# A change to a kernel

A Trainium2 kernel in raw Bass. Each change is traced through the code before it is run; then its result is given, and at the end why.

## The inputs

From the reference program:

~~~python
D_MODEL = 1024
BATCH = 1
SEQ = 256
DEPTH = 1
HEAD_DIM = 64
N_Q_HEADS = D_MODEL // HEAD_DIM
N_KV_HEADS = N_Q_HEADS // 4
Q_PER_KV = N_Q_HEADS // N_KV_HEADS
ATTN_WIDTH = N_Q_HEADS * HEAD_DIM
KV_WIDTH = N_KV_HEADS * HEAD_DIM
WINDOW = 128
ATTN_BLOCK = 128
ROPE_THETA = 10000.0
CONV_WIDTH = D_MODEL
CONV_KERNEL = 3
N_BRANCH = 2
IN_WIDTH = ATTN_WIDTH + 2 * KV_WIDTH + 3 * CONV_WIDTH + N_BRANCH * D_MODEL
N_EXPERTS = 32
TOP_K = 4
D_FF = D_MODEL
SWIGLU_LIMIT = 7.0
SWIGLU_ALPHA = 1.702
MOE_BLOCK = 128
RMS_EPS = 1e-5
kernel_name = "hybrid_swa_shortconv_moe_block"
_drawn_inputs = setup_inputs
def setup_inputs(seed: int = 0) -> dict:
    key = jax.random.key(seed)
    ks = jax.random.split(key, 20)
    f32 = jnp.float32
    nrm = lambda k, shape, s: jax.random.normal(k, shape, f32) * s
    L = DEPTH
    return {
        "x": nrm(ks[0], (BATCH, SEQ, D_MODEL), 1.0),
        "g_mix": 1.0 + nrm(ks[1], (L, D_MODEL), 0.02),
        "w_in": nrm(ks[2], (L, D_MODEL, IN_WIDTH), D_MODEL ** -0.5),
        "b_in": nrm(ks[3], (L, IN_WIDTH), 0.02),
        "sinks": nrm(ks[4], (L, N_Q_HEADS), 0.5),
        "w_conv": nrm(ks[5], (L, CONV_KERNEL, CONV_WIDTH), CONV_KERNEL ** -0.5),
        "w_attn_o": nrm(ks[6], (L, ATTN_WIDTH, D_MODEL), ATTN_WIDTH ** -0.5),
        "w_conv_o": nrm(ks[7], (L, CONV_WIDTH, D_MODEL), CONV_WIDTH ** -0.5),
        "w_out": nrm(ks[8], (L, D_MODEL, D_MODEL), D_MODEL ** -0.5),
        "g_ffn": 1.0 + nrm(ks[9], (L, D_MODEL), 0.02),
        "w_router": nrm(ks[10], (L, D_MODEL, N_EXPERTS), D_MODEL ** -0.5),
        "b_router": nrm(ks[11], (L, N_EXPERTS), 0.01),
        "w_gate": nrm(ks[12], (L, N_EXPERTS, D_MODEL, D_FF), D_MODEL ** -0.5),
        "b_gate": nrm(ks[13], (L, N_EXPERTS, D_FF), 0.02),
        "w_up": nrm(ks[14], (L, N_EXPERTS, D_MODEL, D_FF), D_MODEL ** -0.5),
        "b_up": nrm(ks[15], (L, N_EXPERTS, D_FF), 0.02),
        "w_down": nrm(ks[16], (L, N_EXPERTS, D_FF, D_MODEL), D_FF ** -0.5),
        "b_down": nrm(ks[17], (L, N_EXPERTS, D_MODEL), 0.02),
        "g_final": 1.0 + nrm(ks[18], (D_MODEL,), 0.02),
    }
def setup_inputs(seed=0):
    import zlib
    import numpy as np
    out = dict(_drawn_inputs(seed))
    spreads = {}
    factors = {'sinks': 4.911, 'b_gate': 6.776, 'b_up': 8.0, 'b_down': 6.53, 'g_final': 2.902}
    for name, (base, spread) in spreads.items():
        noise = np.random.default_rng([zlib.crc32(name.encode()), seed]).standard_normal(out[name].shape)
        drawn = base * np.exp(spread * noise) if base else spread * noise
        out[name] = __import__('jax').numpy.asarray(drawn.astype(out[name].dtype))
    for name, factor in factors.items():
        out[name] = (out[name] * factor).astype(out[name].dtype)
    return out
~~~

## The kernel

This version passes the check below. Parts that the changes do not touch are left out, as marked.

~~~python
from contextlib import ExitStack
import concourse.bass as bass
import numpy as np
from concourse import mybir
F32 = mybir.dt.float32
F32R = mybir.dt.float32r
BF16 = mybir.dt.bfloat16
I32 = mybir.dt.int32
U32 = mybir.dt.uint32
ALU = mybir.AluOpType
ACT = mybir.ActivationFunctionType
AX = mybir.AxisListType
P = 128
D = 1024
KB = D // P
T = 256
TT = T // P
HD = 64
NQ = D // HD
NKV = NQ // 4
NE = 32
TOPK = 4
EPS = 1e-5
LIMIT, ALPHA = 7.0, 1.702
CW = 64
# ... lines 26 to 28 left out
NEVER = 999.0
MASKED = -3.0e38
PW = 256
NIN = 6 * NKV + 2
NP1 = NIN + 12
# ... lines 34 to 36 left out
EP = 12
UNROLL = 4
assert EP * UNROLL % RING == 0 and NE % UNROLL == 0
C_ID = 0
C_COL, C_HALF = 128, 129
# ... lines 42 to 61 left out
    half = HD // 2
# ... lines 63 to 72 left out
        self.eng, self.sem, self.n, self.base = eng, sem, 0, 0
    def link(self, ins):
        ins.then_inc(self.sem, 1)
        self.n += 1
        self.eng.wait_ge(self.sem, self.base + self.n)
    def begin_loop(self, i, per_turn):
        self.at, self.per_turn, self.before = self.n, per_turn, self.base
        self.base = self.before + i * per_turn
    def end_loop(self, turns):
        assert self.n - self.at == self.per_turn, (self.n - self.at, self.per_turn)
        self.base = self.before
        self.n = self.at + self.per_turn * turns
def hybrid_block(nc, A, out):
    ctx = ExitStack()
    with ctx:
        def sb(name, shape, dt=F32):
            return ctx.enter_context(nc.sbuf_tensor(name, shape, dt))
        def sem(name):
            return ctx.enter_context(nc.semaphore(name))
        ring_at = -(-nc.sbuf_base // 32) * 32
        ring = sb("ring", [P, RING, KB * PW])
        cst = sb("cst", [P, C_W])
        xres = sb("xres", [P, TT, D])
        normed_at = -(-nc.sbuf_base // 32) * 32
        normed = sb("normed", [P, TT, D])
        ph1_at = -(-nc.sbuf_base // 32) * 32
        h2b = sb("h2b", [P, 3, TT, D], BF16)
        mt_at = -(-nc.sbuf_base // 32) * 32
        mt = sb("mt", [P, KB, T])
        gbc = sb("gbc", [P, D])
# ... lines 103 to 117 stand in the diff
        novt = sb("novt", [P, 1], I32)
        psum = ctx.enter_context(nc.psum_tensor("psum", [P, 8, 512], F32))
# ... lines 120 to 131 left out
        ph1 = nc.alloc_sbuf_tensor_at("ph1", [P, 3072], F32, offset=ph1_at)
        kT = ph1[:, 0:512].rearrange("p (b t) -> p b t", b=2)
# ... lines 134 to 139 stand in the diff
        raw = work[:, 3072:3584].rearrange("p (b t) -> p b t", b=2)
        swp = work[:, 3584:4096].rearrange("p (b t) -> p b t", b=2)
# ... lines 142 to 145 left out
        S = work[:, 256:512]
        xe = work[:, 512:1024].rearrange("p (k c) -> p k c", k=KB)
        gm = work[:, 1024:1536]
        sg = work[:, 1536:2048]
# ... lines 150 to 156 stand in the diff
        top8 = work[:, 4416:4432].rearrange("p (t k) -> p t k", t=TT)
        topf = work[:, 4432:4448].rearrange("p (t k) -> p t k", t=TT)
        topw = work[:, 4448:4456].rearrange("p (t k) -> p t k", t=TT)
        tops = work[:, 4456:4458]
# ... lines 161 to 163 left out
        wT = sb("wT", [NE, T])
# ... lines 165 to 168 left out
        posO = work[:, 4608:4608 + TT * NJ].rearrange("p (t j) -> p t j", t=TT)
        wgtO = work[:, 4608 + 2 * NJ:4608 + 4 * NJ].rearrange("p (t j) -> p t j", t=TT)
        eid = sb("eid", [1, NJ], I32)
# ... lines 172 to 178 stand in the diff
        bias_full = [sem("bias_full0"), sem("bias_full1")]
        dve_step, act_step, pool_step = sem("dve_step"), sem("act_step"), sem("pool_step")
        ssq_ready, ms_ready, rstd_ready, normed_ready = (sem("ssq_ready"), sem("ms_ready"), sem("rstd_ready"),
                                                         sem("normed_ready"))
        par_turned, par_ready, x_turned, hT_ready = sem("par_turned"), sem("par_ready"), sem("x_turned"), sem("hT_ready")
# ... lines 184 to 192 left out
        cc_ready, u_ready, vcur_ready = sem("cc_ready"), sem("u_ready"), sem("vcur_ready")
        z_ready, gates_ready = sem("z_ready"), sem("gates_ready")
        scores_ready, max_ready, p_ready, exp_ready = (sem("scores_ready"), sem("max_ready"), sem("p_ready"),
# ... lines 196 to 202 stand in the diff
        nov_ready, wgt_ready, wT_turned, wT_ready = (sem("nov_ready"), sem("wgt_ready"), sem("wT_turned"),
# ... lines 204 to 214 stand in the diff
        experts = [A[n].rearrange("l e (k p) n -> (l e) p k n", p=P) for n in ("w_up", "w_gate", "w_down")]
        KCOL, VCOL = D // PW, D // PW + 1
        first = (D + 512) // PW
# ... lines 218 to 225 left out
        def _(sp):
# ... lines 227 to 233 left out
            for t in range(TT):
                sp.dma_start(xres[:, t, :], A["x"][0, t * P:(t + 1) * P, :]).then_inc(x_in, 16)
# ... lines 236 to 241 stand in the diff
            def slot_split(n):
                sp.wait_ge(wL0_ready, n + (1 - RING1))
                sp.wait_ge(wL1_ready, n + (1 - RING1))
# ... lines 245 to 287 left out
            sp.wait_ge(nov_ready, 1)
            nov = sp.value_load(novt[0:1, 0:1], min_val=0, max_val=NJ)
# ... lines 290 to 303 stand in the diff
                return psum[:, b, lo:lo + n]
            def project_T(b, n, par, src, wait=None):
# ... lines 306 to 315 left out
            def project(b, n, par, src):
# ... lines 317 to 319 left out
                for t in range(TT):
                    for k in range(KB):
                        for x, w in ((low, wH), (high, wH), (high, wL)):
                            mm = pe.matmul(bank(b, t * PW, PW).rearrange("p (m n) -> p m n", m=2),
# ... lines 324 to 338 stand in the diff
                    mm = pe.matmul(bank(3 + k // 2, (k % 2) * T + t * P, P), xres[:, t, k * P:(k + 1) * P],
                                   diag[:, t, :], start=True, stop=True)
# ... lines 341 to 345 left out
            with pe.Fori(0, NKV) as i:
# ... lines 347 to 377 left out
                for kb in range(2):
                    for h in range(2):
                        mm = pe.matmul(o[64 * h:64 * h + 64, :, 1, :], vcur[:, kb, :],
                                       pT[:, 4 + 2 * h + kb:4 + 2 * h + kb + 5:4, :], start=(kb == 0), stop=(kb == 1),
                                       tile_position=(0, 64 * h))
# ... lines 383 to 388 stand in the diff
                    if n >= NIN + 3:
                        pe.wait_ge(branch_read, n - NIN - 2)
# ... lines 391 to 396 left out
            pe.wait_ge(merged_ready, NKV)
            for i in range(NKV):
                if i == 3:
# ... lines 400 to 414 stand in the diff
            pe.matmul(bank(7, 96, NE), one16, Mb[:, 0, :], start=True, stop=False)
# ... lines 416 to 421 stand in the diff
                    for t in range(TT):
                        for part in range(3):
                            mm = pe.matmul(bank(6, k * CW, CW), h2b[:, part, t, k * P:(k + 1) * P], G[:, t, :],
                                           start=(t == 0 and part == 0), stop=(t == TT - 1 and part == 2))
                mm.then_inc(gathered, 1)
            def wide(b, src, c, first_r, uses, bias):
# ... lines 428 to 433 left out
                for r in range(first_r, first_r + 4):
# ... lines 435 to 437 left out
                    for k2 in range(2):
                        k = 2 * (r % 4) + k2
                        for h in range(2):
                            mm = pe.matmul(psum[64 * h:64 * h + 64, b, :], src[:, k, :], w[:, k2, h * 512:(h + 1) * 512],
# ... lines 442 to 456 stand in the diff
                    tr = pe.transpose(bank(4, t * P, P), Gw[:, t, :, :].rearrange("p h c -> p (h c)"), ident)
                tr.then_inc(S_turned, 1)
            def turn_act(j):
                pe.wait_ge(act_ready, j + 1)
# ... lines 461 to 497 stand in the diff
                for t in range(TT):
                    pe.transpose(psum[0:NE, 6, t * P:(t + 1) * P], pos[:, t, 0:NE], ident)
# ... lines 500 to 509 left out
                for t in range(TT):
                    pe.matmul(bank(6, 352 + (2 + t) * NJ, NJ), posT[:, t * P:(t + 1) * P], ovE, start=True, stop=False)
                    mm = pe.matmul(bank(6, 352 + (2 + t) * NJ, NJ), ones[0:NE, :], ovK, start=False, stop=True)
                mm.then_inc(ov_pe, 1)
# ... lines 514 to 529 stand in the diff
                for t in range(TT):
                    nc.scalar.activation(normed[:, t, :], xres[:, t, :], ACT.Square,
                                         accum_out=small[:, col + t:col + t + 1]).then_inc(ssq_ready, 1)
# ... lines 533 to 543 left out
            def split_high(n, s, uses, par, fresh=False):
                act_e.wait_ge(slot_full[s], uses)
                for m in range(2):
                    if not fresh:
                        act_e.wait_ge(blocks_done, n * 2 + (m - 3))
                    nc.scalar.copy(wH[:, par, m, :, :],
                                   ring[:, s, :].rearrange("p (k n) -> p k n", k=KB)[:, :, m * P:(m + 1) * P],
                                   ).then_inc(wH_ready, 1)
            def split_high_in_turn(i, c):
                split_high(i * 6 + (2 + c), (2 + c) % RING1, i * 32 + 16 * ((2 + c) // RING1 + 1), c % 2)
# ... lines 554 to 562 left out
            for b in range(2):
# ... lines 564 to 569 stand in the diff
                a = 64 * (kv % 2)
# ... lines 571 to 577 stand in the diff
                    ins = nc.scalar.activation(raw[:, b, :], psum[:, 2, b * T:(b + 1) * T], ACT.Identity,
                                               bias=bT[:, bass.ds(i * 2 + b, 1)])
# ... lines 580 to 613 left out
                act_e.wait_ge(o_ready, i + 1)
# ... lines 615 to 641 stand in the diff
            def take_act(j):
                act_e.wait_ge(act_turned, j + 1)
                nc.scalar.copy(aT.rearrange("p (h b) c -> p b h c", h=2),
                               psum[:, 5, :].rearrange("p (b h c) -> p b h c", b=4, h=2)).then_inc(aT_ready, 1)
            def take_y(used):
                act_e.wait_ge(weights_used, used)
                nc.scalar.copy(ysb, psum[:, 7, :]).then_inc(ysb_ready, 1)
# ... lines 649 to 675 stand in the diff
            steps = Steps(dve, dve_step)
            def ms(col):
                v.tensor_scalar(small[:, col + 2:col + 4], small[:, col:col + 2], 1.0 / D, EPS, ALU.mult,
                                ALU.add).then_inc(ms_ready, 1)
# ... lines 680 to 689 left out
            def split_low(n, par):
# ... lines 691 to 693 left out
                v.tensor_tensor(wL[:, p2, 1, :, :], ring[:, s, :].rearrange("p (k n) -> p k n", k=KB)[:, :, P:2 * P],
                                wH[:, p2, 1, :, :].bitcast(F32), ALU.subtract).then_inc(wL1_ready, 1)
# ... lines 696 to 703 stand in the diff
            dve.wait_ge(rstd_ready, 1)
            for t in range(TT):
# ... lines 706 to 712 stand in the diff
                v.scalar_tensor_tensor(hL[:, k, :], psum[:, 3 + k // 2, (k % 2) * T:(k % 2 + 1) * T], g1T[:, k:k + 1],
                                       hH[:, k, :].bitcast(F32), ALU.mult, ALU.subtract).then_inc(hT_ready, 1)
# ... lines 715 to 717 left out
            dve.wait_ge(cst_in, 32)
# ... lines 719 to 724 stand in the diff
                            ALU.add).then_inc(bank6_read, 1)
            with dve.Fori(0, NKV) as i:
# ... lines 727 to 749 left out
                for b in range(2):
                    ins = v.scalar_tensor_tensor(u[:, b, 2:T + 2], psum[:, 1, b * T:(b + 1) * T],
# ... lines 752 to 755 left out
                for tap in range(3):
                    for b in range(2):
# ... lines 758 to 760 left out
                        else:
                            ins = v.scalar_tensor_tensor(ycv[:, b, :], u[:, b, tap:tap + T], w, ycv[:, b, :], ALU.mult, ALU.add)
# ... lines 763 to 769 left out
                for b in range(2):
                    ins = v.scalar_tensor_tensor(ycv[:, b, :],
# ... lines 772 to 786 left out
            for gate in (gc, ga):
                for i in range(NKV):
# ... lines 789 to 798 left out
                    v.tensor_tensor(raw, part.rearrange("p (m t) -> p m t", m=2), gc[:, 2 * i:2 * i + 2, :],
                                    ALU.add).then_inc(msum_ready, 1)
# ... lines 801 to 809 stand in the diff
                dve.wait_ge(blocks_done, 2 * (n + 1))
# ... lines 811 to 825 stand in the diff
            v.tensor_tensor(topw, top8[:, :, 0:TOPK], top8[:, :, 0:1].broadcast_to([P, TT, TOPK]),
                            ALU.subtract).then_inc(shifted_ready, 1)
# ... lines 828 to 831 left out
            for t in range(TT):
                ins = v.tensor_tensor(onehot[:, t], count_up[:, 0:NE].unsqueeze(1).broadcast_to([P, TOPK, NE]),
                                      topf[:, t, 0:TOPK].unsqueeze(2).broadcast_to([P, TOPK, NE]), ALU.is_equal)
            steps.link(ins)
            for t in range(TT):
# ... lines 837 to 860 stand in the diff
            def one_hot_weights(j, table, weights, at):
# ... lines 862 to 865 left out
            def swiglu(j, used):
# ... lines 867 to 874 left out
                v.tensor_tensor(act, uc, sg, ALU.mult).then_inc(act_ready, 1)
# ... lines 876 to 897 stand in the diff
                v.tensor_copy(posT, psum[0:NE, 6, 0:T])
# ... lines 899 to 916 left out
                dve.wait_ge(ov_dve, 3)
# ... lines 918 to 946 stand in the diff
            def split_low(n, s, par):
# ... lines 948 to 952 left out
            with pool.Fori(0, NKV) as i:
                for c in range(1, 7):
# ... lines 955 to 958 left out
                    if c == 5:
                        pool.wait_ge(zH_ready, i + 1)
                        g.tensor_tensor(zL[:, bass.ds(i * 2, 2), :], ycv, zH[:, bass.ds(i * 2, 2), :].bitcast(F32),
# ... lines 962 to 975 stand in the diff
    import concourse.bacc as _bacc
# ... lines 977 to 988 left out
~~~

## The check

Each version is built for the chip and then run in the instruction-level simulator with its race detector on. The run must end, and the outputs must be finite and agree with the reference within bounds. A version can fail by a data race, a semaphore race, a deadlock, NaN or inf, wrong values, a read of memory that it has not written, or a refusal by the build. The simulator fills memory that was never written with NaN and refuses most reads of bytes that still belong to an earlier tile.

## Change 1, to the kernel above

~~~diff
--- before.py
+++ after.py
@@ -103,15 +103,15 @@
         wr = sb("wr", [P, KB, NE])
         brow = sb("brow", [33, 2 * D])
         work = sb("work", [P, 5120])
-        params = sb("params", [84, P])
-        parT = sb("parT", [P, 84])
+        params = sb("params", [92, P])
+        parT = sb("parT", [P, 92])
         snk = sb("snk", [P, NQ])
         brt = sb("brt", [P, NE])
         small = sb("small", [P, 64])
         G = sb("G", [P, TT, CW], BF16)
         tri16 = sb("tri16", [P, 2 * P], BF16)
-        pos = sb("pos", [P, TT, NE + 1])
-        wgt = sb("wgt", [P, TT, NE + 1])
+        pos = sb("pos", [P, TT, NE])
+        wgt = sb("wgt", [P, TT, NE])
         Mf = sb("Mf", [P, TT, NE])
         Mb = sb("Mb", [P, TT, NE], BF16)
         cnt = sb("cnt", [P, NE])
@@ -134,6 +134,7 @@
         V = ph1[:, 512:1024].rearrange("p (a c) -> p a c", a=TT)
         vcur = ph1[:, 1024:1152].rearrange("p (a c) -> p a c", a=TT)
         q = ph1[:, 1152:1664].rearrange("p (b t) -> p b t", b=2)
+        xT = ph1[:, 0:2048].rearrange("p (k t) -> p k t", k=KB)
         diag = work[:, 0:2 * P].rearrange("p (t c) -> p t c", t=TT)
         sm = work[:, 0:1536]
         pT = work[:, 1536:3072].rearrange("p (n q) -> p n q", q=P)
@@ -150,7 +151,8 @@
         uc = work[:, 2048:2560]
         act = work[:, 2560:3072]
         aT = work[:, 3072:3584].rearrange("p (k c) -> p k c", k=KB)
-        bdn = work[0:NE, 2560:3584]
+        bdn = mt[0:NE, 0:4, :].rearrange("e k t -> e (k t)")
+        G0 = work[:, 1024:1152].rearrange("p (t c) -> p t c", t=TT)
         ysb = work[:, 3584:4096]
         onehot = work[:, 4096:4352].rearrange("p (t k e) -> p t k e", t=TT, k=TOPK)
         lg = work[:, 4352:4416].rearrange("p (t e) -> p t e", t=TT)
@@ -172,7 +174,7 @@
         ident, tri, ones = cst[:, C_ID:C_ID + P], cst[:, C_TRI:C_TRI + P], cst[:, C_ONE:C_ONE + P]
         iota = cst[:, C_IOTA:C_IOTA + CW]
         count_up = cst[:, C_UP:C_UP + CW]
-        g1T, bT, wcT = parT[:, 0:8], parT[:, 8:60], parT[:, 60:84]
+        g1T, bT, wcT, g2T = parT[:, 0:8], parT[:, 8:60], parT[:, 60:84], parT[:, 84:92]
         slot_full = [sem(f"slot_full{s}") for s in range(RING)]
         weights_used = sem("weights_used")
         x_in, par_in, cst_in, small_in = sem("x_in"), sem("par_in"), sem("cst_in"), sem("small_in")
@@ -196,7 +198,8 @@
                                                        sem("exp_ready"))
         pT_turned, pT_ready, o_ready = sem("pT_turned"), sem("pT_ready"), sem("o_ready")
         branch_read, merged_ready, x1_ready = sem("branch_read"), sem("merged_ready"), sem("x1_ready")
-        h2T_turned, h2T_ready, logits_ready = sem("h2T_turned"), sem("h2T_ready"), sem("logits_ready")
+        xT_turned, xT_ready, logits_ready = sem("xT_turned"), sem("xT_ready"), sem("logits_ready")
+        wr_ready, xn_ready = sem("wr_ready"), sem("xn_ready")
         part_ready, rest_ready = sem("part_ready"), sem("rest_ready")
         shifted_ready, topexp_ready, M_ready, ranks_ready = (sem("shifted_ready"), sem("topexp_ready"),
                                                              sem("M_ready"), sem("ranks_ready"))
@@ -204,11 +207,12 @@
                                                      sem("wT_ready"))
         G_ready, Gw_ready, gathered, xe_ready = sem("G_ready"), sem("Gw_ready"), sem("gathered"), sem("xe_ready")
         gmin_ready, sig_ready, act_ready = sem("gmin_ready"), sem("sig_ready"), sem("act_ready")
-        act_turned, aT_ready, S_turned, S_ready, ysb_ready, scattered = (
-            sem("act_turned"), sem("aT_ready"), sem("S_turned"), sem("S_ready"), sem("ysb_ready"), sem("scattered"))
+        act_turned, aT_ready, S_turned, S_ready, ysb_ready, sums_ready = (
+            sem("act_turned"), sem("aT_ready"), sem("S_turned"), sem("S_ready"), sem("ysb_ready"), sem("sums_ready"))
         ov_pe, ov_dve = sem("ov_pe"), sem("ov_dve")
         bdn_in = sem("bdn_in")
-        gfin_in, x2_ready, out_ready, out_done = sem("gfin_in"), sem("x2_ready"), sem("out_ready"), sem("out_done")
+        gfin_in, out_ready, last_ready, out_done = sem("gfin_in"), sem("out_ready"), sem("last_ready"), sem("out_done")
+        scaled_ready, last_ssq_ready = sem("scaled_ready"), sem("last_ssq_ready")
         def pieces(w):
             return w.rearrange("(k p) n -> p k n", p=P)
         w_in, w_ao, w_co, w_o = (pieces(A[n][0]) for n in ("w_in", "w_attn_o", "w_conv_o", "w_out"))
@@ -236,6 +240,7 @@
             sp.dma_start(params[0:8, :], A["g_mix"][0].rearrange("(r c) -> r c", c=P)).then_inc(par_in, 16)
             sp.dma_start(params[8:60, :], A["b_in"][0].rearrange("(r c) -> r c", c=P)).then_inc(par_in, 16)
             sp.dma_start(params[60:84, :], A["w_conv"][0].rearrange("j (r c) -> (j r) c", c=P)).then_inc(par_in, 16)
+            sp.dma_start(params[84:92, :], A["g_ffn"][0].rearrange("(r c) -> r c", c=P)).then_inc(par_in, 16)
             load1(0, w_in[:, :, KCOL * PW:(KCOL + 1) * PW])
             load1(1, w_in[:, :, VCOL * PW:(VCOL + 1) * PW])
             load1(2, w_in[:, :, 0:PW])
@@ -290,14 +295,16 @@
             with sp.If(nov > 0):
                 sp.wait_ge(ov_dve, 3)
                 with sp.Fori(0, nov) as j:
-                    sp.wait_ge(scattered, j + (NE + 1))
+                    sp.wait_ge(weights_used, j * EP + NE * EP)
                     e = sp.value_load(eid[0:1, bass.ds(j, 1)], min_val=0, max_val=NE - 1)
                     load_bias(e, 0)
                     for r in range(EP):
                         load_piece(e, 0, r)
+            sp.wait_ge(out_ready, 1)
+            sp.dma_start(out[0, 0:P, :], normed[:, 0, :]).then_inc(out_done, 16)
             sp.wait_ge(out_ready, 2)
-            sp.dma_start(out[0].rearrange("(t p) d -> p t d", p=P), normed[:, :, :]).then_inc(out_done, 16)
-            sp.wait_ge(out_done, 16)
+            sp.dma_start(out[0, P:2 * P, 0:512], normed[:, 1, 0:512]).then_inc(out_done, 16)
+            sp.wait_ge(out_done, 48)
         @block.tensor
         def _(pe):
             def bank(b, lo=0, n=512):
@@ -324,15 +331,9 @@
                                            x[:, k, t * P:(t + 1) * P], w[:, par, :, k, :],
                                            start=(k == 0 and x is low), stop=(k == KB - 1 and w is wL))
                 mm.then_inc(blocks_done, 2)
-            def turn_normed(done):
-                for k in range(KB):
-                    for t in range(TT):
-                        tr = pe.transpose(bank(3 + k // 2, (k % 2) * T + t * P, P), normed[:, t, k * P:(k + 1) * P], ident)
-                    if k % 2:
-                        tr.then_inc(done, 1)
             pe.wait_ge(cst_in, 16)
-            pe.wait_ge(par_in, 48)
-            pe.transpose(bank(7, 0, 84), params[:, :], ident[0:84, 0:84]).then_inc(par_turned, 1)
+            pe.wait_ge(par_in, 64)
+            pe.transpose(bank(7, 0, 92), params[:, :], ident[0:92, 0:92]).then_inc(par_turned, 1)
             pe.wait_ge(diag_ready, 1)
             for k in range(KB):
                 for t in range(TT):
@@ -383,6 +384,26 @@
                 mm.then_inc(o_ready, 1)
                 pe.wait_ge(z_ready, i + 1)
                 pe.wait_ge(gates_ready, i * 2 + 2)
+            def turn_x(i):
+                pe.wait_ge(x1_ready, i + 1)
+                for k in range(2 * i, 2 * i + 2):
+                    for t in range(TT):
+                        tr = pe.transpose(bank(3 + i, (k % 2) * T + t * P, P), xres[:, t, k * P:(k + 1) * P], ident)
+                tr.then_inc(xT_turned, 1)
+            def route(i):
+                if i == 0:
+                    pe.wait_ge(wr_ready, 1)
+                pe.wait_ge(xT_ready, i + 1)
+                for t in range(TT):
+                    for k in range(2 * i, 2 * i + 2):
+                        mm = pe.matmul(bank(7, t * NE, NE), xT[:, k, t * P:(t + 1) * P], wr[:, k, :],
+                                       start=(k == 0), stop=(k == KB - 1), skip_group_check=True)
+                if i == 3:
+                    mm.then_inc(logits_ready, 1)
+            def seed(t, h):
+                pe.wait_ge(x1_ready, 3 + h)
+                pe.matmul(bank(2 * t + h), ident, xres[:, t, h * 512:(h + 1) * 512], start=True, stop=False,
+                          skip_group_check=True)
             n = NIN
             for src in ((zH, zL), (aH, aL)):
                 for i in range(NKV):
@@ -400,15 +421,17 @@
                     pe.wait_ge(x1_ready, 1)
                 project(n % 3, n, n % 2, (mH, mL))
                 n += 1
-            pe.wait_ge(normed_ready, 2)
-            turn_normed(h2T_turned)
-            pe.wait_ge(small_in, 16 * 5)
-            pe.wait_ge(h2T_ready, 4)
-            for t in range(TT):
-                for k in range(KB):
-                    mm = pe.matmul(bank(7, t * NE, NE), mt[:, k, t * P:(t + 1) * P], wr[:, k, :],
-                                   start=(k == 0), stop=(k == KB - 1))
-            mm.then_inc(logits_ready, 1)
+                if i >= 2:
+                    route(i - 2)
+                if i >= 1:
+                    turn_x(i - 1)
+            turn_x(3)
+            route(2)
+            seed(0, 0)
+            route(3)
+            seed(1, 0)
+            seed(0, 1)
+            seed(1, 1)
             pe.wait_ge(M_ready, 1)
             one16, tr16 = tri16[:, P:2 * P], tri16[:, 0:P]
             pe.matmul(bank(7, 64, NE), tr16, Mb[:, 0, :], start=True, stop=True)
@@ -416,6 +439,14 @@
             pe.matmul(bank(7, 96, NE), tr16, Mb[:, 1, :], start=False, stop=True)
             pe.matmul(bank(7, 128, NE), one16, Mb[:, 0, :], start=True, stop=False)
             pe.matmul(bank(7, 128, NE), one16, Mb[:, 1, :], start=False, stop=True).then_inc(ranks_ready, 1)
+            def gather_first():
+                pe.wait_ge(normed_ready, 2)
+                pe.wait_ge(G_ready, 1)
+                for k in range(KB):
+                    for t in range(TT):
+                        mm = pe.matmul(bank(6, k * CW, CW), normed[:, t, k * P:(k + 1) * P], G0[:, t, :],
+                                       start=(t == 0), stop=(t == TT - 1))
+                mm.then_inc(gathered, 1)
             def gather(nth):
                 pe.wait_ge(G_ready, nth + 1)
                 for k in range(KB):
@@ -442,15 +473,16 @@
                                            start=(bias is None and k == 0), stop=(k == KB - 1),
                                            tile_position=(0, 64 * h))
                     mm.then_inc(weights_used, 1)
-            def scatter(nth, chunk):
-                pe.wait_ge(ysb_ready, chunk + 1)
-                pe.wait_ge(S_ready, chunk + 1)
+            def scatter(nth, last=False):
+                pe.wait_ge(ysb_ready, nth)
+                pe.wait_ge(S_ready, nth)
                 for t in range(TT):
                     for h in range(2):
                         mm = pe.matmul(bank(2 * t + h), S[64 * h:64 * h + 64, t * P:(t + 1) * P],
                                        ysb[64 * h:64 * h + 64, :], start=False, stop=False, skip_group_check=True,
                                        tile_position=(64 * h, 0))
-                mm.then_inc(scattered, 1)
+                        if last:
+                            mm.then_inc(sums_ready, 1)
             def turn_weights(j):
                 pe.wait_ge(Gw_ready, j + 1)
                 for t in range(TT):
@@ -461,37 +493,46 @@
                 for b in range(4):
                     tr = pe.transpose(bank(5, b * P, P), act[:, b * P:(b + 1) * P], ident)
                 tr.then_inc(act_turned, 1)
-            pe.wait_ge(part_ready, 3)
-            pe.wait_ge(h2T_ready, 4)
-            gather(0)
-            pe.wait_ge(wgt_ready, 1)
-            for t in range(TT):
-                tr = pe.transpose(psum[0:NE, 5, t * P:(t + 1) * P], wgt[:, t, 0:NE], ident)
-            tr.then_inc(wT_turned, 1)
-            pe.wait_ge(wT_ready, 1)
-            pe.wait_ge(bdn_in, 16)
-            pe.wait_ge(x1_ready, NKV)
-            for t in range(TT):
-                for h in range(2):
-                    pe.matmul(bank(2 * t + h), wT[:, t * P:(t + 1) * P], bdn[:, h * 512:(h + 1) * 512], start=True,
-                              stop=False, skip_group_check=True)
-            with pe.Fori(0, NE // UNROLL) as it:
+            def add_routed_b_down():
+                pe.wait_ge(wT_ready, 1)
+                pe.wait_ge(bdn_in, 16)
+                for t in range(TT):
+                    for h in range(2):
+                        pe.matmul(bank(2 * t + h), wT[:, t * P:(t + 1) * P], bdn[:, h * 512:(h + 1) * 512], start=False,
+                                  stop=False, skip_group_check=True)
+            def turn(it, first=False, last=False):
                 def uses(s, p):
                     return it * (16 * UNROLL * EP // RING) + 16 * (uses1(s) + p // RING + 1)
                 for c in range(UNROLL):
                     j = it * UNROLL + c
                     pe.wait_ge(bias_full[c % 2], it * (32 * UNROLL // 2) + 32 * (c // 2 + 1))
                     pe.wait_ge(xe_ready, j + 1)
-                    pe.wait_ge(S_ready, j + 1)
+                    if last and c == UNROLL - 1:
+                        pe.wait_ge(wgt_ready, 1)
+                        for t in range(TT):
+                            tr = pe.transpose(psum[0:NE, 6, t * P:(t + 1) * P], wgt[:, t, :], ident)
+                        tr.then_inc(wT_turned, 1)
+                    if not (first and c == 0):
+                        pe.wait_ge(S_ready, j)
                     wide(4, xe, c, 0, uses, (c % 2, 0))
+                    if last and c == UNROLL - 1:
+                        add_routed_b_down()
                     wide(5, xe, c, 4, uses, (c % 2, 1))
-                    scatter(j, j)
-                    gather(j + 1)
+                    if not (first and c == 0):
+                        scatter(j)
+                    if not (last and c == UNROLL - 1):
+                        if first and c == 0:
+                            pe.wait_ge(part_ready, 3)
+                        gather(j + 1)
                     turn_act(j)
                     turn_weights(j)
                     pe.wait_ge(aT_ready, j + 1)
                     wide(7, aT, c, 8, uses, None)
-            scatter(NE, NE)
+            gather_first()
+            turn(0, first=True)
+            with pe.Fori(1, NE // UNROLL - 1) as it:
+                turn(it)
+            turn(NE // UNROLL - 1, last=True)
             pe.wait_ge(nov_ready, 1)
             nov = pe.value_load(novt[0:1, 0:1], min_val=0, max_val=NJ)
             with pe.If(nov > 0):
@@ -514,16 +555,18 @@
                 with pe.Fori(0, nov) as j:
                     def uses(s, p):
                         return j * 16 + 16 * (uses1(s) + NE * EP // RING + 1)
-                    gather(j + (NE + 1))
+                    gather(j + NE)
                     pe.wait_ge(bias_full[0], j * 32 + 32 * (NE // 2 + 1))
-                    pe.wait_ge(xe_ready, j + (NE + 2))
+                    pe.wait_ge(xe_ready, j + (NE + 1))
+                    pe.wait_ge(S_ready, j + NE)
                     wide(4, xe, 0, 0, uses, (0, 0))
                     wide(5, xe, 0, 4, uses, (0, 1))
+                    scatter(j + NE)
                     turn_act(j + NE)
                     turn_weights(j + NE)
                     pe.wait_ge(aT_ready, j + (NE + 1))
                     wide(7, aT, 0, 8, uses, None)
-                    scatter(j + (NE + 1), j + (NE + 1))
+            scatter(nov + NE, last=True)
         @block.scalar
         def _(act_e):
             def square_sums(col):
@@ -564,6 +607,7 @@
                 ins = nc.scalar.activation(raw[:, b, :], psum[:, 7, b * T:(b + 1) * T], ACT.Identity,
                                            bias=bT[:, 2 * KCOL + b:2 * KCOL + b + 1])
             ins.then_inc(raw_ready, 1)
+            split_high(3, 0, 32, 1)
             act_e.wait_ge(kz_ready, 1)
             act_e.wait_ge(rotated, 1)
             for kv in range(NKV):
@@ -571,7 +615,6 @@
                 for h in range(2):
                     nc.scalar.copy(kz[64 * h:64 * h + 64, kv, h, :], kT[a:a + 64, kv // 2, :]).then_inc(kz_ready, 1)
             with act_e.Fori(0, NKV) as i:
-                split_high_in_turn(i, 1)
                 act_e.wait_ge(blocks_done, i * 12 + 6)
                 act_e.wait_ge(rotated, i + 1)
                 for b in range(2):
@@ -615,27 +658,36 @@
                 nc.scalar.copy(aH[:, bass.ds(i * 2, 2), :].rearrange("p m t -> p (m t)"),
                                psum[:, 6, :]).then_inc(aH_ready, 1)
                 act_e.wait_ge(u_ready, i + 1)
+                split_high_in_turn(i, 7)
+            def take_x(i):
+                act_e.wait_ge(xT_turned, i + 1)
+                nc.scalar.copy(xT[:, 2 * i:2 * i + 2, :].rearrange("p k t -> p (k t)"), psum[:, 3 + i, :]).then_inc(xT_ready, 1)
             for n in range(NIN, NP1):
-                if n + 1 < NP1:
+                if NIN < n < NP1 - 1:
                     split_high(n + 1, (n + 1) % RING1, 16 * ((n + 1) // RING1 + 1), (n + 1) % 2)
                 i = n - NIN - NKV
                 if 0 <= i < NKV:
                     act_e.wait_ge(msum_ready, i + 1)
                     nc.scalar.copy(mH[:, 2 * i:2 * i + 2, :], raw).then_inc(mH_ready, 1)
-            act_e.wait_ge(merged_ready, NKV)
+                i = n - NIN - 2 * NKV
+                if i >= 0:
+                    if i:
+                        take_x(i - 1)
+                    act_e.wait_ge(x1_ready, i + 1)
+                    act_e.wait_ge(ssq_ready, TT * (i + 1))
+                    for t in range(TT):
+                        nc.scalar.activation(ph1[:, 2048 + t * PW:2048 + (t + 1) * PW], xres[:, t, i * PW:(i + 1) * PW],
+                                             ACT.Square, accum_out=small[:, 8 + 4 * t + i:9 + 4 * t + i],
+                                             ).then_inc(ssq_ready, 1)
             act_e.dma_start(bdn, A["b_down"][0]).then_inc(bdn_in, 16)
-            act_e.wait_ge(x1_ready, NKV)
-            square_sums(6)
+            act_e.wait_ge(rstd_ready, 2)
+            nc.scalar.activation(normed[:, 1, :], xres[:, 1, :], ACT.Copy, scale=small[:, 21:22]).then_inc(xn_ready, 1)
+            act_e.wait_ge(shifted_ready, 1)
+            nc.scalar.activation(topw, topw, ACT.Exp).then_inc(topexp_ready, 1)
             act_e.wait_ge(normed_ready, 2)
-            for b in range(4):
-                act_e.wait_ge(h2T_turned, b + 1)
-                nc.scalar.copy(mt[:, 2 * b:2 * b + 2, :].rearrange("p k t -> p (k t)"), psum[:, 3 + b, :]).then_inc(h2T_ready, 1)
+            act_e.wait_ge(logits_ready, 1)
             nc.scalar.copy(h2b[:, 0, :, :], normed[:, :, :]).then_inc(part_ready, 1)
             act_e.dma_start(gbc[:, :], A["g_final"].rearrange("(a d) -> a d", a=1).partition_broadcast(P)).then_inc(gfin_in, 16)
-            act_e.wait_ge(shifted_ready, 1)
-            nc.scalar.activation(topw, topw, ACT.Exp).then_inc(topexp_ready, 1)
-            act_e.wait_ge(rest_ready, 1)
-            nc.scalar.copy(h2b[:, 1, :, :], normed[:, :, :]).then_inc(part_ready, 1)
             def take_gathered(nth):
                 act_e.wait_ge(gathered, nth + 1)
                 nc.scalar.copy(xe.rearrange("p k c -> p (k c)"), psum[:, 6, :]).then_inc(xe_ready, 1)
@@ -649,27 +701,44 @@
             def squash(j):
                 act_e.wait_ge(gmin_ready, j + 1)
                 nc.scalar.activation(sg, gm, ACT.Sigmoid, scale=ALPHA).then_inc(sig_ready, 1)
-            act_e.wait_ge(ysb_ready, 1)
-            take_gathered(0)
-            act_e.wait_ge(wT_turned, 1)
-            nc.scalar.copy(wT[:, :], psum[0:NE, 5, 0:256]).then_inc(wT_ready, 1)
-            with act_e.Fori(0, NE // UNROLL) as it:
+            def turn(it, last=False):
                 for c in range(UNROLL):
                     j = it * UNROLL + c
+                    if last and c == UNROLL - 1:
+                        act_e.wait_ge(wT_turned, 1)
+                        nc.scalar.copy(wT[:, :], psum[0:NE, 6, 0:T]).then_inc(wT_ready, 1)
                     squash(j)
-                    take_gathered(j + 1)
+                    if last and c == UNROLL - 1:
+                        nc.scalar.activation(small[:, 63:64], cst[:, C_HALF:C_HALF + 1], ACT.Square)
+                    else:
+                        take_gathered(j + 1)
                     take_act(j)
                     take_y(it * (UNROLL * EP) + (c + 1) * EP)
+            take_gathered(0)
+            act_e.wait_ge(rest_ready, 1)
+            nc.scalar.copy(h2b[:, 1, :, :], normed[:, :, :]).then_inc(part_ready, 1)
+            turn(0)
+            with act_e.Fori(1, NE // UNROLL - 1) as it:
+                turn(it)
+            turn(NE // UNROLL - 1, last=True)
             act_e.wait_ge(nov_ready, 1)
             nov = act_e.value_load(novt[0:1, 0:1], min_val=0, max_val=NJ)
             with act_e.If(nov > 0):
                 with act_e.Fori(0, nov) as j:
-                    take_gathered(j + (NE + 1))
+                    take_gathered(j + NE)
                     squash(j + NE)
                     take_act(j + NE)
                     take_y(j * EP + (NE + 1) * EP)
-            act_e.wait_ge(x2_ready, 1)
-            square_sums(48)
+            act_e.wait_ge(part_ready, 3)
+            for nth, (lo, n) in enumerate(((0, 2), (2, 1), (3, 1))):
+                act_e.wait_ge(sums_ready, lo + n)
+                nc.scalar.activation(ph1[:, lo * 512:(lo + n) * 512], psum[:, lo:lo + n, :].rearrange("p b n -> p (b n)"),
+                                     ACT.Square, accum_out=small[:, 48 + nth:49 + nth]).then_inc(last_ssq_ready, 1)
+            act_e.wait_ge(scaled_ready, 4)
+            act_e.wait_ge(rstd_ready, 4)
+            nc.scalar.activation(normed[:, 1, 512:], normed[:, 1, 512:], ACT.Copy, scale=small[:, 55:56]).then_inc(last_ready, 1)
+            act_e.wait_ge(last_ready, 1)
+            act_e.dma_start(out[0, P:2 * P, 512:D], normed[:, 1, 512:]).then_inc(out_done, 16)
         @block.vector
         def _(dve):
             v = nc.vector
@@ -696,8 +765,6 @@
             def split_low_in_turn(i, c):
                 split_low(i * 6 + (2 + c), (2 + c, c % 2))
             v.memset(u[:, :, 0:2], 0.0)
-            v.memset(pos[:, :, NE:NE + 1], NEVER)
-            v.memset(wgt[:, :, NE:NE + 1], 0.0)
             dve.wait_ge(cst_in, 16)
             dve.wait_ge(ssq_ready, 2)
             ms(0)
@@ -706,7 +773,7 @@
                 ins = v.tensor_scalar(diag[:, t, :], ident, small[:, 4 + t:5 + t], None, ALU.mult)
             ins.then_inc(diag_ready, 1)
             dve.wait_ge(par_turned, 1)
-            v.tensor_copy(parT[:, :], psum[:, 7, 0:84]).then_inc(par_ready, 1)
+            v.tensor_copy(parT[:, :], psum[:, 7, 0:92]).then_inc(par_ready, 1)
             dve.wait_ge(par_ready, 1)
             for k in range(KB):
                 dve.wait_ge(hH_ready, 2 * (k // 2) + 2)
@@ -719,6 +786,8 @@
             steps.link(v.tensor_copy(tri16[:, :], cst[:, C_TRI:C_TRI + 2 * P]))
             dve.wait_ge(raw_ready, 1)
             rotate(kT)
+            dve.wait_ge(small_in, 16 * 5)
+            v.tensor_tensor(wr[:, :, :], wr[:, :, :], g2T.unsqueeze(2).broadcast_to([P, KB, NE]), ALU.mult).then_inc(wr_ready, 1)
             dve.wait_ge(blocks_done, 4)
             dve.wait_ge(small_in, 16 * 5)
             v.tensor_tensor(V, psum[:, 6, :].rearrange("p (t c) -> p t c", t=TT), bv.unsqueeze(1).broadcast_to([P, TT, PW]),
@@ -801,9 +870,6 @@
                     dve.wait_ge(mH_ready, i + 1)
                     v.tensor_tensor(mL[:, 2 * i:2 * i + 2, :], raw, mH[:, 2 * i:2 * i + 2, :].bitcast(F32),
                                     ALU.subtract).then_inc(merged_ready, 1)
-            dve.wait_ge(merged_ready, NKV)
-            v.memset(S, 0.0).then_inc(S_ready, 1)
-            v.memset(ysb, 0.0).then_inc(ysb_ready, 1)
             for i in range(NKV):
                 if n + 1 < NP1:
                     split_low(n + 1, None)
@@ -811,15 +877,19 @@
                 xs = xres[:, :, i * PW:(i + 1) * PW]
                 v.tensor_tensor(xs, psum[:, n % 3, :].rearrange("p (t c) -> p t c", t=TT), xs, ALU.add).then_inc(x1_ready, 1)
                 n += 1
-            dve.wait_ge(ssq_ready, 4)
-            ms(6)
+            dve.wait_ge(ssq_ready, 2 + TT * NKV)
+            steps.link(v.tensor_reduce(small[:, 16:18], small[:, 8:16].rearrange("p (t i) -> p t i", t=TT), AX.X, ALU.add))
+            ms(16)
+            dve.wait_ge(xT_turned, 4)
+            v.tensor_copy(xT[:, 6:8, :].rearrange("p k t -> p (k t)"), psum[:, 6, :]).then_inc(xT_ready, 1)
             dve.wait_ge(rstd_ready, 2)
+            v.scalar_tensor_tensor(normed[:, 0, :], xres[:, 0, :], small[:, 20:21], gbc[:, :], ALU.mult,
+                                   ALU.mult).then_inc(normed_ready, 1)
+            dve.wait_ge(logits_ready, 1)
             for t in range(TT):
-                v.scalar_tensor_tensor(normed[:, t, :], xres[:, t, :], small[:, 10 + t:11 + t], gbc[:, :], ALU.mult,
-                                       ALU.mult).then_inc(normed_ready, 1)
-            dve.wait_ge(logits_ready, 1)
-            steps.link(v.tensor_tensor(lg, psum[:, 7, 0:2 * NE].rearrange("p (t e) -> p t e", t=TT),
-                                       brt[:, :].unsqueeze(1).broadcast_to([P, TT, NE]), ALU.add))
+                ins = v.scalar_tensor_tensor(lg[:, t, :], psum[:, 7, t * NE:(t + 1) * NE], small[:, 20 + t:21 + t], brt[:, :],
+                                             ALU.mult, ALU.add)
+            steps.link(ins)
             for t in range(TT):
                 ins = v.max(top8[:, t, :], lg[:, t, :])
             steps.link(ins)
@@ -837,24 +907,12 @@
                 ins = v.tensor_reduce(Mf[:, t, :], onehot[:, t].rearrange("p k e -> p e k"), AX.X, ALU.add)
             steps.link(ins)
             v.tensor_copy(Mb[:, :, :], Mf[:, :, :]).then_inc(M_ready, 1)
-            dve.wait_ge(topexp_ready, 1)
-            steps.link(v.tensor_reduce(tops, topw, AX.X, ALU.add))
-            steps.link(v.reciprocal(tops, tops))
-            steps.link(v.tensor_tensor(topw, topw, tops.unsqueeze(2).broadcast_to([P, TT, TOPK]), ALU.mult))
-            for t in range(TT):
-                ins = v.tensor_tensor(onehot[:, t], onehot[:, t], topw[:, t, :].unsqueeze(2).broadcast_to([P, TOPK, NE]),
-                                      ALU.mult)
-            steps.link(ins)
-            for t in range(TT):
-                ins = v.tensor_reduce(wgt[:, t, 0:NE], onehot[:, t].rearrange("p k e -> p e k"), AX.X, ALU.add)
-            ins.then_inc(wgt_ready, 1)
             dve.wait_ge(ranks_ready, 1)
             steps.link(v.scalar_tensor_tensor(pos[:, :, 0:NE], psum[:, 7, 64:128].rearrange("p (t e) -> p t e", t=TT),
                                               -NEVER, Mf[:, :, :], ALU.add, ALU.mult))
             steps.link(v.tensor_scalar(pos[:, :, 0:NE], pos[:, :, 0:NE], NEVER, None, ALU.add))
             def one_hot(nth, table, at):
-                if not isinstance(nth, int):
-                    dve.wait_ge(gathered, nth)
+                dve.wait_ge(gathered, nth)
                 for t in range(TT):
                     ins = v.tensor_scalar(G[:, t, :], iota, table[:, t, at], None, ALU.is_equal)
                 ins.then_inc(G_ready, 1)
@@ -876,22 +934,41 @@
             def take_weights(j):
                 dve.wait_ge(S_turned, j + 1)
                 v.tensor_copy(S, psum[:, 4, 0:256]).then_inc(S_ready, 1)
-            one_hot(0, pos, slice(0, 1))
+            for t in range(TT):
+                ins = v.tensor_scalar(G0[:, t, :], iota, pos[:, t, 0:1], None, ALU.is_equal)
+            ins.then_inc(G_ready, 1)
+            dve.wait_ge(topexp_ready, 1)
+            steps.link(v.tensor_reduce(tops, topw, AX.X, ALU.add))
+            steps.link(v.reciprocal(tops, tops))
+            steps.link(v.tensor_tensor(topw, topw, tops.unsqueeze(2).broadcast_to([P, TT, TOPK]), ALU.mult))
+            for t in range(TT):
+                ins = v.tensor_tensor(onehot[:, t], onehot[:, t], topw[:, t, :].unsqueeze(2).broadcast_to([P, TOPK, NE]),
+                                      ALU.mult)
+            steps.link(ins)
+            for t in range(TT):
+                ins = v.tensor_reduce(wgt[:, t, :], onehot[:, t].rearrange("p k e -> p e k"), AX.X, ALU.add)
+            ins.then_inc(wgt_ready, 1)
             steps.link(v.tensor_copy(cnt[:, :], psum[:, 7, 128:128 + NE]))
             for k in range(NK):
                 ins = v.tensor_scalar(more[:, k * NE:(k + 1) * NE], cnt[:, :], float((k + 1) * CAP), None, ALU.is_gt)
             steps.link(ins)
             steps.link(v.tensor_reduce(small[:, 54:55], more[:, :], AX.X, ALU.add))
             v.tensor_copy(novt[:, :], small[:, 54:55]).then_inc(nov_ready, 1)
-            with dve.Fori(0, NE // UNROLL) as it:
-                steps.begin_loop(it, UNROLL)
+            dve.wait_ge(wgt_ready, 1)
+            def turn(it, last=False):
                 for c in range(UNROLL):
                     j = it * UNROLL + c
                     one_hot_weights(j, pos, wgt, bass.ds(j, 1))
-                    one_hot(j + 1, pos, bass.ds(j + 1, 1))
+                    if not (last and c == UNROLL - 1):
+                        one_hot(j + 1, pos, bass.ds(j + 1, 1))
                     swiglu(j, it * (UNROLL * EP) + c * EP)
                     take_weights(j)
-                steps.end_loop(NE // UNROLL)
+            turn(0)
+            with dve.Fori(1, NE // UNROLL - 1) as it:
+                steps.begin_loop(it - 1, UNROLL)
+                turn(it)
+                steps.end_loop(NE // UNROLL - 2)
+            turn(NE // UNROLL - 1, last=True)
             nov = dve.value_load(novt[0:1, 0:1], min_val=0, max_val=NJ)
             with dve.If(nov > 0):
                 dve.wait_ge(ov_pe, 1)
@@ -918,29 +995,39 @@
                 at0 = steps.n
                 with dve.Fori(0, nov) as j:
                     steps.begin_loop(j, 1)
-                    one_hot(j + (NE + 1), posO, bass.ds(j, 1))
+                    one_hot(j + NE, posO, bass.ds(j, 1))
                     one_hot_weights(j + NE, posO, wgtO, bass.ds(j, 1))
                     swiglu(j + NE, j * EP + NE * EP)
                     take_weights(j + NE)
                     steps.base = steps.before
-            dve.wait_ge(scattered, nov + (NE + 1))
-            for t in range(TT):
-                ins = v.tensor_tensor(xres[:, t, :], psum[:, 2 * t:2 * t + 2, :].rearrange("p h n -> p (h n)"), xres[:, t, :], ALU.add)
-            ins.then_inc(x2_ready, 1)
-            dve.wait_ge(ssq_ready, 6)
-            ms(48)
+            dve.wait_ge(gfin_in, 16)
+            dve.wait_ge(part_ready, 3)
+            def scale(b):
+                dve.wait_ge(sums_ready, b + 1)
+                t, half = b // 2, slice(b % 2 * 512, (b % 2 + 1) * 512)
+                v.tensor_tensor(normed[:, t, half], psum[:, b, :], gbc[:, half], ALU.mult).then_inc(scaled_ready, 1)
+            scale(0)
+            scale(1)
+            dve.wait_ge(last_ssq_ready, 1)
+            v.tensor_scalar(small[:, 52:53], small[:, 48:49], 1.0 / D, EPS, ALU.mult, ALU.add).then_inc(ms_ready, 1)
+            scale(2)
             dve.wait_ge(rstd_ready, 3)
-            dve.wait_ge(gfin_in, 16)
-            for t in range(TT):
-                v.scalar_tensor_tensor(normed[:, t, :], xres[:, t, :], small[:, 52 + t:53 + t], gbc[:, :], ALU.mult,
-                                       ALU.mult).then_inc(out_ready, 1)
+            dve.wait_ge(scaled_ready, 2)
+            v.tensor_scalar(normed[:, 0, :], normed[:, 0, :], small[:, 54:55], None, ALU.mult).then_inc(out_ready, 1)
+            scale(3)
+            dve.wait_ge(last_ssq_ready, 3)
+            steps.link(v.tensor_tensor(small[:, 51:52], small[:, 49:50], small[:, 50:51], ALU.add))
+            v.tensor_scalar(small[:, 53:54], small[:, 51:52], 1.0 / D, EPS, ALU.mult, ALU.add).then_inc(ms_ready, 1)
+            dve.wait_ge(rstd_ready, 4)
+            dve.wait_ge(scaled_ready, 3)
+            v.tensor_scalar(normed[:, 1, 0:512], normed[:, 1, 0:512], small[:, 55:56], None, ALU.mult).then_inc(out_ready, 1)
         @block.gpsimd
         def _(pool):
             g = nc.gpsimd
-            def rstd(nth, col):
+            def rstd(nth, col, n=2):
                 pool.wait_ge(ms_ready, nth)
-                g.tensor_tensor(small[:, col + 4:col + 6], small[:, col + 2:col + 4],
-                                cst[:, C_HALF:C_HALF + 1].broadcast_to([P, 2]), ALU.pow).then_inc(rstd_ready, 1)
+                g.tensor_tensor(small[:, col + 4:col + 4 + n], small[:, col + 2:col + 2 + n],
+                                cst[:, C_HALF:C_HALF + 1].broadcast_to([P, n]), ALU.pow).then_inc(rstd_ready, 1)
             g.memset(kz, 0.0).then_inc(kz_ready, 1)
             pool.wait_ge(cst_in, 16)
             rstd(1, 0)
@@ -962,14 +1049,17 @@
                                         ALU.subtract).then_inc(zL_ready, 1)
             for n in range(NIN + 1, NP1):
                 split_low(n, n % RING1, n % 2)
-            rstd(2, 6)
+            rstd(2, 16)
+            pool.wait_ge(xn_ready, 1)
+            g.tensor_tensor(normed[:, 1, :], normed[:, 1, :], gbc[:, :], ALU.mult).then_inc(normed_ready, 1)
             pool.wait_ge(part_ready, 1)
-            pool.wait_ge(h2T_turned, 4)
+            pool.wait_ge(gathered, 1)
             g.tensor_tensor(normed[:, :, :], normed[:, :, :], h2b[:, 0, :, :], ALU.subtract).then_inc(rest_ready, 1)
             pool.wait_ge(part_ready, 2)
             pool.wait_ge(rest_ready, 1)
             g.tensor_tensor(h2b[:, 2, :, :], normed[:, :, :], h2b[:, 1, :, :], ALU.subtract).then_inc(part_ready, 1)
-            rstd(3, 48)
+            rstd(3, 50, 1)
+            rstd(4, 51, 1)
 _INS = ["x", "g_mix", "w_in", "b_in", "sinks", "w_conv", "w_attn_o", "w_conv_o", "w_out", "g_ffn", "w_router", "b_router",
         "w_gate", "b_gate", "w_up", "b_up", "w_down", "b_down", "g_final"]
 def kernel(**inputs):
~~~

### Trace

1. The diff, in order.
 - Allocations: `params`/`parT` go from 84 to 92. `pos` and `wgt` lose a column.
 - Views: `xT` is ph1[0:2048], `bdn` moves to mt, `G0` is work[1024:1152], and `g2T` is added.
 - Semaphores: out go h2T_turned, h2T_ready, scattered and x2_ready. In come xT_turned, xT_ready, wr_ready, xn_ready, sums_ready, last_ready, scaled_ready and last_ssq_ready.
 - SP: g_ffn goes into params[84:92], the overflow loads wait on weights_used, and the output is sent in parts.
 - PE: `turn_normed` goes. `turn_x` (banks 3 to 6), `route` (bank 7), `seed` (banks 0 to 3) and `gather_first` (bank 6) come. Scatter runs one expert late, and the expert loop is peeled at both ends.
 - ACT: split 3 is hoisted, squares are taken per slice, the wT copy moves to bank 6, and the final squares are read from PSUM.
 - DVE: wr is scaled, sums go to small[16:22], the weights come later, and the final scaling is done in quarters.
 - Pool: half of normed, and rstd 3 and 4.

2. Space and parameters. `params` still costs 512 B per partition, `parT` gains 32 B, and pos and wgt lose 8 B each. The PE waits par_in 64 for four DMAs, and 8+52+24+8 = 92 rows match `bank(7, 0, 92)`. g2T is copied before `par_ready`. The wr product waits `small_in` 80, and `route(0)` waits `wr_ready`. This closes.

3. Does the hoisted split match its index? The old turn i, c=1 was block 6i+3, slot 0, count 32i+32. The hoisted call is (3, 0, 32, 1). The call at the end of turn i is c=7: block 6i+9, slot 9%3=0 with RING1=3 (which the literal call implies), count 32i+64, parity 1. Turn 3 gives block 27 = NIN+1 with count 160, which the later loop skips through `NIN < n`. Its waits are blocks_done 51 and 52, met by the turn's own blocks up to 25. No cycle appears.

4. Residual phase, hand run. NIN=26, and n=34..37 use banks 1, 2, 0, 1. PE order:
 - project 34;
 - project 35, turn_x(0);
 - project 36, route(0), turn_x(1);
 - project 37, route(1), turn_x(2);
 - turn_x(3), route(2), seed(0,0), route(3), then the other seeds.

 ACT at n=35 waits `xT_turned` 1 and copies bank 3. At n=36 it copies bank 4, and at n=37 bank 5. DVE copies bank 6 after `xT_turned` 4. Each wait is met by an instruction earlier in the other queue, so there is no deadlock. The fourth `xT_ready` increment comes from DVE after `ssq_ready` 10, whose last increments ACT makes after its third copy. The Trainium skill describes ScalarE's queue as strict FIFO, and the first three increments are issued ahead of those squares.

5. Do the route matmuls accumulate? `start=(k == 0)` with t outside k, and k limited to 2i and 2i+1. All go to bank 7: t=0 to columns 0:32, t=1 to columns 32:64, on all 128 partitions. Page "PSUM — Partial Sum Buffer" of the Trainium skill states that a starting matmul clears written bits over the whole 2 KiB bank in the quadrants it writes, and that a non-starting matmul overwrites where the bit is clear. By hand:
 - route(0), t=0, k=0: start clears the bank's bits, writes columns 0:32 and sets their bits. k=1 adds.
 - route(0), t=1, k=0: start clears the bank's bits again, columns 0:32 included, then sets 32:64. k=1 adds. The data in 0:32 remain with clear bits.
 - route(1), t=0, k=2: start is False and the bits of 0:32 are clear, so it overwrites. The sum of k=0 and 1 is lost. k=3 adds.
 - route(1), t=1, k=2, 3: the bits of 32:64 are set, so they add.
 - route(2), route(3): both halves add.

 Tokens 0..127 therefore get logits from k=2..7 only, while tokens 128..255 get all eight. The removed loop ran k=0..7 for one t before starting the next, so its second start harmed only bits no longer needed. `skip_group_check=True` changes no flag. Does anything restore the bits or data between? In route(0) to route(1) only `turn_x` and `project` intervene, on banks 4 and 1, never bank 7. The failure stands on every schedule.

6. How large is the effect? A quarter of the 1024-term dot product is missing for half the tokens. x is of order 1 and w_router has scale 1/32, so a normalised logit is of order 1 and the missing part is about 0.5. The top-4 choice among 32 experts and its softmax weights change for many tokens. The values stay finite: rstd comes from full squares, and the exponentials are of shifted logits at or below zero. Extra load on an expert goes to the overflow path, so no NaN follows.

7. Seeds. Banks 0..3 start from `ident` times xres, with `x1_ready` 3 for columns 0:512 and 4 for 512:1024. Bank 0 was last read for n=36 (x1_ready 3), bank 2 for n=35, bank 1 for n=37 (x1_ready 4), and bank 3 by ACT before xT_ready 1. Later matmuls there are `start=False` with bits set over full banks, so they add. Correct.

8. Aliases. h2b part 0 overwrites xT only after ACT waits `logits_ready`. The ACT scratch ph1[2048:2560] is reused after `ssq_ready` 2(i+1), which covers its own previous pair. bdn is loaded after ACT waited x1_ready 4, so all projections that read merged data are done. G0 shares gm's bytes, and `one_hot(1)` waits gathered 1 before swiglu(0). Pool's in-place residual waits `gathered` 1, so `gather_first` has read normed.

9. Expert loop counts. G_ready is 1 from G0 plus 31, so 32, and gathered is also 32. Overflow begins at `gather(NE)`, needing G_ready 33, which `one_hot(NE)` gives after gathered 32. scatter(j) needs ysb_ready and S_ready j, and take_weights(j) overwrites S after S_turned j+1, issued behind that scatter. In the last turn the wT transpose into bank 6 follows xe_ready 32. Peeled turns 0 and 7 with Fori 1..6 make `end_loop(6)` right.

10. Tail. The last scatter gives sums_ready 1..4 in bank order. ACT squares lo+n = 2, 3, 4, while DVE scales bank b after b+1. Both read banks 0 to 3 with no order between the two readers. The skill warns of simultaneous reads of one bank, so a conflict is a possible later objection, if reads against reads are policed. A similar pairing is not resolvable from the printed lines. SP's out_done 48 equals three DMAs.

11. Weighing. Step 5 is certain on every schedule and sits early, at the router. Step 10's read-with-read overlap comes later and depends on whether the race detector counts it. The forecast is a run that ends with finite outputs wrong mainly for the first 128 tokens, because the second start in bank 7 makes the first group's next matmul overwrite.

Verdict before the run: it gives wrong values (chance of passing: 5 in 100).

### Result

The version failed with a data race.

~~~text
PsumBankConflict: PSUM bank conflict (core 0): Activation READ(psum) and the earlier DVE READ(psum) both use PSUM bank 0, partitions 0-31, and nothing orders them: the earlier instruction is DVE instruction #550 and engine Activation is only synchronized with DVE instructions through #549.
Prior Instruction I-4969 : DVE TensorTensor wait:S[sums_ready]>=1 out=[dt.float32@normed_set:[[2048, 128], [1, 512]]] in=[dt.float32@psum_set:[[4096, 128], [1, 512]], dt.float32@gbc_set:[[1024, 128], [1, 512]]] op=AluOpType.mult  update:S[scaled_ready]++1
Current Instruction I-4141 : ACT Activation wait:S[sums_ready]>=2 out=[dt.float32@ph1_59_set:[[3072, 128], [1, 1024]], dt.float32@small_set+48:[[64, 128], [1, 1]]] in=[dt.float32@psum_set:[[4096, 128], [1, 1024]], 0, 1, 0] func=ActivationFunctionType.Square  update:S[last_ssq_ready]++1
~~~

## Trying a fix

Step 10: DVE #550 is `scale(0)`, behind `sums_ready` 1; ACT's Square waits only for 2, so both read bank 0 unordered. ACT must wait `scaled_ready` `lo + n`, covering banks 0 to 3. Step 5's second start in `route` also needs mending: only t=0, k=0 may start.

~~~diff
--- before.py
+++ after.py
@@ -398,5 +398,5 @@
                     for k in range(2 * i, 2 * i + 2):
                         mm = pe.matmul(bank(7, t * NE, NE), xT[:, k, t * P:(t + 1) * P], wr[:, k, :],
-                                       start=(k == 0), stop=(k == KB - 1), skip_group_check=True)
+                                       start=(k == 0 and t == 0), stop=(k == KB - 1), skip_group_check=True)
                 if i == 3:
                     mm.then_inc(logits_ready, 1)
@@ -733,4 +733,5 @@
             for nth, (lo, n) in enumerate(((0, 2), (2, 1), (3, 1))):
                 act_e.wait_ge(sums_ready, lo + n)
+                act_e.wait_ge(scaled_ready, lo + n)
                 nc.scalar.activation(ph1[:, lo * 512:(lo + n) * 512], psum[:, lo:lo + n, :].rearrange("p b n -> p (b n)"),
                                      ACT.Square, accum_out=small[:, 48 + nth:49 + nth]).then_inc(last_ssq_ready, 1)
~~~

Each Square now follows the DVE reads of its banks. No cycle forms: `scaled_ready` 2 precedes DVE's wait for the first Square, and 3 and 4 precede its wait for `last_ssq_ready` 3. In bank 7 one start clears the bits, so t=1, k=0 overwrites and every later product adds. No space changes. The remaining risk is a value fault or late race that the stopped run hid. Chance of passing: 84 in 100.

The patched version deadlocked.

~~~text
DeadlockException: Deadlock detected!
simulate(): machine quiescent with 8 timeline(s) still parked — deadlock:
  The program has branches, so an instruction said to be still to come may never run.
  Core 0: DVE is stuck at I-4987 (TensorScalarPtr, kernel.py:1021): dve_step (Sem123) is 92 and must be >= 104. DVE I-4872 (TensorScalarPtr, kernel.py:978) would have added 1, but DVE has gone past it and it hasn't run.
  Core 0: PE is stuck at I-5128 (EventSemaphore, just after kernel.py:481): barrier_Pool_Activation_PE_DVE_SP_release (Sem97) is 0 and must be >= 1. PL I-5135 (EventSemaphore) would add 4, but comes 4 instructions after I-5119, where PL is stuck.
  Core 0: PL is stuck at I-5119 (TensorTensor, kernel.py:1030): ms_ready (Sem127) is 3 and must be >= 4. DVE I-4987 (TensorScalarPtr, kernel.py:1021) would add 1, but DVE is stuck at it.
[cut]
~~~

### A second try, on top of the first

The first fault is gone: ACT and DVE pass the bank reads, and a deadlock that it hid shows. DVE stands before the write of `small[:, 53:54]`, with `dve_step` at 92 against 104. `link` waits for `base + n`, and `n` counts every link when the program is built, those under `dve.If(nov > 0)` too. The 12 missing steps are likely that branch's, skipped with `nov` at 0; a taken branch would add steps by `nov`. The change put the first printed `steps.link` after the branch: the sum into `small[:, 51:52]`. Pool's `ms_ready` 3 against 4 and PE's barrier follow from it. The sum needs a count independent of the branch. `last_ssq_ready` stands at exactly 3 there, so the sum can make it 4. No other printed link follows the branch.

~~~diff
--- before.py
+++ after.py
@@ -1018,5 +1018,6 @@
             scale(3)
             dve.wait_ge(last_ssq_ready, 3)
-            steps.link(v.tensor_tensor(small[:, 51:52], small[:, 49:50], small[:, 50:51], ALU.add))
+            v.tensor_tensor(small[:, 51:52], small[:, 49:50], small[:, 50:51], ALU.add).then_inc(last_ssq_ready, 1)
+            dve.wait_ge(last_ssq_ready, 4)
             v.tensor_scalar(small[:, 53:54], small[:, 51:52], 1.0 / D, EPS, ALU.mult, ALU.add).then_inc(ms_ready, 1)
             dve.wait_ge(rstd_ready, 4)
~~~

All three Squares have incremented before the sum, so 4 can only mean that the sum is done, whether the branch runs or not. ACT waits nowhere on this semaphore, and DVE's wait for 3 precedes the new increment. Pool then gets `ms_ready` 4 and the last output parts follow. No semaphore or space is added. What remains open is the comparison of values, which neither run reached. Chance of passing: 88 in 100.

The patched version passed the check.

The run confirms that both stops are gone and that the values agree; the patched version was not run on a chip. The patch cures both faults and gives up the overlap of ACT's and DVE's reads of one bank. `scale(b)` could wait for the Squares instead. The `route` edit was in both tries, so no run tested it alone. The deadlock message names I-4872 at kernel.py:978, which by the diff's line numbers lies inside `dve.If(nov > 0)`, as a counted step that DVE has gone past and that has not run. That all 12 missing steps are the branch's links still rests on left-out lines.

## Why change 1 failed

The rule that decides the first fault is in the message and in the Trainium skill's "PSUM — Partial Sum Buffer": two engines on one bank and quadrant collide, reads against reads included. Both waits on `sums_ready` are met by PE alone, so they order neither reader behind the other.

A chip could be harmed whenever the two reads overlap: the page reports `PSUM_COLLISION` and mostly wrong data for colliding readers. The original kernel was protected because DVE alone read those banks, into xres, and ACT squared xres after `x2_ready`.

The second fault has its own rule. A total that Python keeps while the program is built holds at run time only if every counted increment is executed. After a branch that may be skipped, or a loop whose turns are read at run time, a wait needs a count that is the same on every path, or one computed from the run-time value, as `scatter(nov + NE, last=True)` does. The old tail had no `link`: it used `x2_ready`, `ssq_ready` and `rstd_ready`, which do not use that total.

The trace in hindsight. Step 10 had the pair in hand: "Both read banks 0 to 3 with no order between the two readers." It then made the conflict depend on whether "reads against reads are policed", and step 11 ranked it as a doubt. The cited skill page says plainly that ScalarE-read with VectorE-read collides. Its remark that "A similar pairing is not resolvable from the printed lines" closed nothing, because both waits, `sums_ready` lo+n and b+1, are printed.

Step 11 also ranked by program position. Wrong logits only show in the comparison after the run, while the conflict stops the run.

The second fault was in no step. Step 9 checked the turns of `end_loop(6)`, and step 10 checked the tail's semaphores, but neither asked what `steps.n` holds after `dve.If(nov > 0)`.

Step 5's arithmetic holds by the page's written-bit rule, but its effect was not seen, since the one run with the old starts stopped at the bank conflict, before values were compared. The patched version starts only at t=0, k=0 and passes, which shows that the new flags work and does not measure the old ones.

To carry over. When a change lets ScalarE and VectorE both read results straight from PSUM, check every shared bank and quadrant for a semaphore between the two readers; two waits on the same TensorE count do not order them, and read against read collides. When it adds a counted wait after a runtime branch, check that the count matches the steps executed on each path, whether or not the branch runs.
